# Order of the ScalarE work inside one attention step: exponential, probability-transpose evacuation and output copy

A Trainium2 kernel in raw Bass, reviewed for correctness before it was run.

## The reference

~~~python
import jax, jax.numpy as jnp
from jax import lax
import numpy as np
D_MODEL = 1024
BATCH = 1
SEQ = 1024
DEPTH = 1
ATT_HEADS = 8
ATT_HEAD_DIM = 64
ATT_WIDTH = ATT_HEADS * ATT_HEAD_DIM
Q_BLOCK = 128
CONV_WIDTH = 512
CONV_TAPS = 31
SC_WIDTH = 512
SC_TAPS = 3
N_BRANCH = 3
_IN_SIZES = (ATT_WIDTH, ATT_WIDTH, ATT_WIDTH, ATT_HEADS,
             CONV_WIDTH, CONV_WIDTH, SC_WIDTH, SC_WIDTH, SC_WIDTH)
IN_COLS = sum(_IN_SIZES)
IN_SPLITS = [sum(_IN_SIZES[:i + 1]) for i in range(len(_IN_SIZES) - 1)]
N_EXPERTS = 32
N_GROUPS = 8
EXPERTS_PER_GROUP = N_EXPERTS // N_GROUPS
TOP_K = 2
EXPERT_FF = 512
DISPATCH_BLOCK = 256
DEEPNORM_ALPHA = (2 * DEPTH) ** 0.25
DEEPNORM_BETA = (8 * DEPTH) ** -0.25
LN_EPS = 1e-5
kernel_name = "fox_conformer_shortconv_grouped_moe_deepnorm"
def layer_norm(x, g, b):
    xf = x.astype(jnp.float32)
    mu = jnp.mean(xf, axis=-1, keepdims=True)
    xc = xf - mu
    var = jnp.mean(xc * xc, axis=-1, keepdims=True)
    y = xc * lax.rsqrt(var + LN_EPS) * g.astype(jnp.float32) + b.astype(jnp.float32)
    return y.astype(x.dtype)
def causal_depthwise_conv(x, w):
    taps, chans = w.shape
    return lax.conv_general_dilated(
        x, w[:, None, :].astype(x.dtype), window_strides=(1,),
        padding=((taps - 1, 0),), dimension_numbers=("NWC", "WIO", "NWC"),
        feature_group_count=chans)
def fox_attention(q, k, v, f_logit):
    B, S, H, Dh = q.shape
    scale = Dh ** -0.5
    c = jnp.cumsum(jax.nn.log_sigmoid(f_logit.astype(jnp.float32)), axis=1)
    c = jnp.transpose(c, (0, 2, 1))
    q = jnp.transpose(q, (0, 2, 1, 3))
    k = jnp.transpose(k, (0, 2, 1, 3))
    v = jnp.transpose(v, (0, 2, 1, 3))
    outs = []
    for i in range(S // Q_BLOCK):
        lo, hi = i * Q_BLOCK, (i + 1) * Q_BLOCK
        qb = q[:, :, lo:hi]
        kb = k[:, :, :hi]
        vb = v[:, :, :hi]
        s = jnp.einsum("bhqd,bhkd->bhqk", qb, kb).astype(jnp.float32) * scale
        s = s + c[:, :, lo:hi, None] - c[:, :, None, :hi]
        mask = (lo + jnp.arange(Q_BLOCK))[:, None] >= jnp.arange(hi)[None, :]
        s = jnp.where(mask, s, -jnp.inf)
        p = jax.nn.softmax(s, axis=-1).astype(vb.dtype)
        outs.append(jnp.einsum("bhqk,bhkd->bhqd", p, vb))
    o = jnp.concatenate(outs, axis=2)
    return jnp.transpose(o, (0, 2, 1, 3)).reshape(B, S, H * Dh)
def hybrid_mixer(x, w_in, b_forget, conv_w, conv_b, conv_ln_g, conv_ln_b, sc_w,
                 w_branch, w_gate, b_gate, w_out):
    B, S, _ = x.shape
    z = x @ w_in
    q, k, v, f, glu_a, glu_g, sc_b, sc_c, sc_h = jnp.split(z, IN_SPLITS, axis=-1)
    shp = (B, S, ATT_HEADS, ATT_HEAD_DIM)
    br_att = fox_attention(q.reshape(shp), k.reshape(shp), v.reshape(shp), f + b_forget)
    u = glu_a * jax.nn.sigmoid(glu_g)
    u = causal_depthwise_conv(u, conv_w) + conv_b
    br_conv = jax.nn.silu(layer_norm(u, conv_ln_g, conv_ln_b))
    br_sc = sc_b * causal_depthwise_conv(sc_c * sc_h, sc_w)
    merged = None
    for n, br in enumerate((br_att, br_conv, br_sc)):
        gate = jax.nn.sigmoid(x @ w_gate[n] + b_gate[n])
        term = gate * (br @ w_branch[n])
        merged = term if merged is None else merged + term
    return merged @ w_out
def grouped_moe(x, w_router, b_router, w_up, w_down):
    B, S, D = x.shape
    T = B * S
    M = DISPATCH_BLOCK
    xt = x.reshape(T, D)
    logits = (xt @ w_router).astype(jnp.float32) + b_router.astype(jnp.float32)
    probs = jax.nn.softmax(logits, axis=-1).reshape(T, N_GROUPS, EXPERTS_PER_GROUP)
    vals, idx = lax.top_k(probs, TOP_K)
    best = jnp.argmax(vals.sum(-1), axis=-1)
    sel_vals = jnp.take_along_axis(vals, best[:, None, None], axis=1)[:, 0]
    sel_idx = jnp.take_along_axis(idx, best[:, None, None], axis=1)[:, 0] \
        + best[:, None] * EXPERTS_PER_GROUP
    gates = sel_vals / jnp.sum(sel_vals, axis=-1, keepdims=True)
    A = T * TOP_K
    e_flat = sel_idx.reshape(A).astype(jnp.int32)
    g_flat = gates.reshape(A)
    tok_flat = jnp.arange(A, dtype=jnp.int32) // TOP_K
    order = jnp.argsort(e_flat)
    e_sorted = e_flat[order]
    counts = jnp.bincount(e_flat, length=N_EXPERTS).astype(jnp.int32)
    padded = (counts + M - 1) // M * M
    pad_end = jnp.cumsum(padded)
    pad_start = pad_end - padded
    start = jnp.cumsum(counts) - counts
    dest = pad_start[e_sorted] + jnp.arange(A, dtype=jnp.int32) - start[e_sorted]
    n_blocks = (A + N_EXPERTS * (M - 1) + M - 1) // M
    P = n_blocks * M
    slot_tok = jnp.full((P,), T, jnp.int32).at[dest].set(tok_flat[order])
    slot_gate = jnp.zeros((P,), jnp.float32).at[dest].set(g_flat[order])
    block_expert = jnp.minimum(
        jnp.searchsorted(pad_end, jnp.arange(n_blocks, dtype=jnp.int32) * M, side="right"),
        N_EXPERTS - 1)
    x_pad = jnp.concatenate([xt, jnp.zeros((1, D), xt.dtype)], axis=0)
    xs = x_pad[slot_tok].reshape(n_blocks, M, D)
    def expert_block(args):
        xb, e = args
        a, g = jnp.split(xb @ w_up[e], 2, axis=-1)
        return (jax.nn.silu(g) * a) @ w_down[e]
    ys = lax.map(expert_block, (xs, block_expert)).reshape(P, D)
    out = jax.ops.segment_sum(ys * slot_gate[:, None].astype(ys.dtype), slot_tok,
                              num_segments=T + 1)[:T]
    return out.reshape(B, S, D)
def setup_inputs(seed: int = 0) -> dict:
    key = jax.random.key(seed)
    ks = jax.random.split(key, 24)
    f32 = jnp.float32
    L, D = DEPTH, D_MODEL
    nrm = lambda k, shape: jax.random.normal(k, shape, f32)
    x = nrm(ks[0], (BATCH, SEQ, D))
    w_in = nrm(ks[1], (L, D, IN_COLS)) * D ** -0.5
    b_forget = 3.0 + 0.1 * nrm(ks[2], (L, ATT_HEADS))
    conv_w = nrm(ks[3], (L, CONV_TAPS, CONV_WIDTH)) * CONV_TAPS ** -0.5
    conv_b = 0.02 * nrm(ks[4], (L, CONV_WIDTH))
    conv_ln_g = 1.0 + 0.02 * nrm(ks[5], (L, CONV_WIDTH))
    conv_ln_b = 0.02 * nrm(ks[6], (L, CONV_WIDTH))
    sc_w = nrm(ks[7], (L, SC_TAPS, SC_WIDTH)) * SC_TAPS ** -0.5
    w_branch = nrm(ks[8], (L, N_BRANCH, ATT_WIDTH, D)) * (ATT_WIDTH ** -0.5 * DEEPNORM_BETA)
    w_gate = nrm(ks[9], (L, N_BRANCH, D, D)) * D ** -0.5
    b_gate = 0.02 * nrm(ks[10], (L, N_BRANCH, D))
    w_out = nrm(ks[11], (L, D, D)) * (D ** -0.5 * DEEPNORM_BETA)
    ln1_g = 1.0 + 0.02 * nrm(ks[12], (L, D))
    ln1_b = 0.02 * nrm(ks[13], (L, D))
    w_up = nrm(ks[14], (L, N_EXPERTS, D, 2 * EXPERT_FF)) * D ** -0.5
    w_down = nrm(ks[15], (L, N_EXPERTS, EXPERT_FF, D)) * (EXPERT_FF ** -0.5 * DEEPNORM_BETA)
    ln2_g = 1.0 + 0.02 * nrm(ks[16], (L, D))
    ln2_b = 0.02 * nrm(ks[17], (L, D))
    w_router = nrm(ks[18], (D, N_EXPERTS)) * D ** -0.5
    b_router = 0.01 * nrm(ks[19], (N_EXPERTS,))
    return {"x": x, "w_in": w_in, "b_forget": b_forget, "conv_w": conv_w,
            "conv_b": conv_b, "conv_ln_g": conv_ln_g, "conv_ln_b": conv_ln_b,
            "sc_w": sc_w, "w_branch": w_branch, "w_gate": w_gate, "b_gate": b_gate,
            "w_out": w_out, "ln1_g": ln1_g, "ln1_b": ln1_b, "w_up": w_up,
            "w_down": w_down, "ln2_g": ln2_g, "ln2_b": ln2_b,
            "w_router": w_router, "b_router": b_router}
def reference(x, w_in, b_forget, conv_w, conv_b, conv_ln_g, conv_ln_b, sc_w,
              w_branch, w_gate, b_gate, w_out, ln1_g, ln1_b, w_up, w_down,
              ln2_g, ln2_b, w_router, b_router):
    for l in range(DEPTH):
        h = hybrid_mixer(x, w_in[l], b_forget[l], conv_w[l], conv_b[l], conv_ln_g[l],
                         conv_ln_b[l], sc_w[l], w_branch[l], w_gate[l], b_gate[l], w_out[l])
        x = layer_norm(DEEPNORM_ALPHA * x + h, ln1_g[l], ln1_b[l])
        m = grouped_moe(x, w_router, b_router, w_up[l], w_down[l])
        x = layer_norm(DEEPNORM_ALPHA * x + m, ln2_g[l], ln2_b[l])
    return x
_drawn_inputs = setup_inputs
def setup_inputs(seed=0):
    import zlib
    import numpy as np
    out = dict(_drawn_inputs(seed))
    spreads = {}
    factors = {'b_forget': 34.808,
     'conv_b': 3.859,
     'conv_ln_g': 4.329,
     'conv_ln_b': 7.729,
     'b_gate': 5.446,
     'ln2_g': 8.203,
     'ln2_b': 8.23}
    for name, (base, spread) in spreads.items():
        noise = np.random.default_rng([zlib.crc32(name.encode()), seed]).standard_normal(out[name].shape)
        drawn = base * np.exp(spread * noise) if base else spread * noise
        out[name] = __import__('jax').numpy.asarray(drawn.astype(out[name].dtype))
    for name, factor in factors.items():
        out[name] = (out[name] * factor).astype(out[name].dtype)
    return out
~~~

## The kernel before

This version passed the check below.

Parts that the change does not touch are left out, as marked.

~~~python
import numpy as np
import concourse.bass as bass
from concourse import mybir
from contextlib import ExitStack
FP32 = mybir.dt.float32
FP32R = mybir.dt.float32r
BF16 = mybir.dt.bfloat16
I32 = mybir.dt.int32
ALU = mybir.AluOpType
ACT = mybir.ActivationFunctionType
AX = mybir.AxisListType
P = 128
SEQ = 1024
D = 1024
KT = D // P
TT = SEQ // P
HALF = 512
HEADS, DH = 8, 64
W = 512
CT = W // P
CTAPS, STAPS = 31, 3
NBR = 3
# ... lines 23 to 25 left out
KC = 4
RING = 4
RING5 = 3
ROW_CONVW = 0
ROW_SCW = CTAPS
ROW_CONVB = ROW_SCW + STAPS
ROW_LNG = ROW_CONVB + 1
ROW_LNB = ROW_LNG + 1
ROW_BGATE = ROW_LNB + 1
ROWS = ROW_BGATE + NBR * D // W
NE, NG, EPG, TOPK = 32, 8, 4, 2
FF = 512
NBLK = NE + (SEQ * TOPK) // P
NB1 = NBLK + 1
NO_TOK, NO_ROW = 4 * SEQ, 8 * SEQ
UPT, DNT = D // P, FF // P
XT = UPT + DNT
RRAW, RSPL = 12, 6
ALPHA = 2.0 ** 0.25
EPS = 1e-5
MASKED = -1e30
KB = 1024
PASSES = 3
CONV_LINKS = CTAPS + STAPS
LN_D = 5
KINDS = ("g", "a", "c", "h", "b", "q", "k", "v")
COL = dict(g=G0, a=A0, c=C0, h=H0, b=B0, q=Q0, k=K0, v=V0)
NCH = 2 * len(KINDS)
RAW2 = 16 * CT * NCH // RING
def program(nc, x, w_in, b_forget, conv_w, conv_b, conv_ln_g, conv_ln_b, sc_w,
# ... lines 56 to 61 left out
    def sem(name):
        return ctx.enter_context(nc.semaphore(name))
    with ctx:
        ctx.enter_context(nc.sbuf_tensor("whole_map", [P, 207 * KB // 4], FP32))
# ... lines 66 to 100 left out
        AUG = DH + 2
# ... lines 102 to 186 left out
        ps = ctx.enter_context(nc.psum_tensor("ps", [P, 8, HALF], FP32))
        forget_d = nc.dram_tensor("forget_d", [HEADS, 2, 2, SEQ], FP32, kind="Internal").ap()
        conv_d = nc.dram_tensor("conv_d", [W, SEQ], FP32, kind="Internal").ap()
        sc_d = nc.dram_tensor("sc_d", [W, SEQ], FP32, kind="Internal").ap()
        x1_d = nc.dram_tensor("x1_d", [SEQ, D], FP32, kind="Internal").ap()
        y_d = nc.dram_tensor("y_d", [TOPK * SEQ, D], FP32, kind="Internal").ap()
# ... lines 193 to 445 left out
        def _(pe):
# ... lines 447 to 454 left out
            HALVES = ((0, 0, HALF), (1, HALF, 2 * HALF))
# ... lines 456 to 528 left out
                for k in range(nk):
                    for n, (v, p) in enumerate(((v_hi, pt_hi), (v_hi, pt_lo), (v_lo, pt_hi))):
                        last = nc.tensor.matmul(ps[:, 6, 0:2 * P], v[:, k, :], p[:, t // 2 % 2, k, :],
                                                start=k == 0 and n == 0, stop=k == nk - 1 and n == PASSES - 1)
                last.then_inc(o_ok, 1)
            def transpose_v(i, half):
                if half == 0:
                    pe.wait_ge(v_in, 16 * (i + 1))
                pe.wait_ge(v_l, 2 * i + half + 1)
                for k in range(KC):
                    kk = half * KC + k
                    last = nc.tensor.transpose(ps[:, 7, k * P:(k + 1) * P], vt_raw[:, kk * P:(kk + 1) * P], ident[:])
                last.then_inc(v_t, 1)
            def pe_step(i, g):
                scores(i, g)
                for lag, what in ((2, transpose_p), (3, attend)):
                    j, t = (i, g - lag) if g >= lag else (i - 1, g - lag + 2 * TT)
                    if (what is transpose_p or t % 2) and not (isinstance(j, int) and j < 0):
                        what(j, t)
                if g in (2, 3):
                    transpose_v(i, g - 2)
            for g in range(2 * TT):
                pe_step(0, g)
            with nc.tensor.Fori(1, HEADS // 2) as i:
                for g in range(2 * TT):
                    pe_step(i, g)
            last_pair = HEADS // 2 - 1
            attend(last_pair, 2 * TT - 3)
            transpose_p(last_pair, 2 * TT - 2)
            transpose_p(last_pair, 2 * TT - 1)
            attend(last_pair, 2 * TT - 1)
            for m in range(NBR):
                with nc.tensor.Fori(0, KT) as i:
                    for c in range(RING5):
                        pe.wait_ge(lo5, (m * KT + i) * RING5 + c + 1 + RING5)
                        if c == 0:
                            pe.wait_ge(gate_ok, m * KT + i + 1)
                        if c == 2:
                            pe.wait_ge(br_l, m + 1)
                            pe.wait_ge(merge_ok, m * KT + i + 1)
                        mh, ml = (xt_hi, xt_lo) if c < 2 else (br_hi, br_lo)
                        k0 = KC * c if c < 2 else 0
                        product(lambda h, n: ps[:, (0 if c < 2 else 2) + h, :],
                                [(lambda k, w=w: w[:, c, k - k0, :], lambda k, a, b, v=v: v[:, k, a:b])
                                 for w, v in ((w_hi, mh), (w_hi, ml), (w_lo, mh))],
                                range(k0, k0 + KC), HALVES, c != 1, (0, 1) if c else ()).then_inc(used5, 1)
            def project(t):
                pe.wait_ge(ms_l, t + 1)
                pe.wait_ge(y1_ok, t + 1)
                product(lambda h, n: ps[:, h, :],
                        [(lambda k, s=s: s[:, k, :], lambda k, a, b, v=v: v[:, k, a:b]) for s, v in ((ms_hi, wo_hi), (ms_hi, wo_lo), (ms_lo, wo_hi))],
                        range(KT), HALVES, True, (0, 1)).then_inc(y_mm, 1)
            def route(t):
                pe.wait_ge(x1_ok, t + 1)
                pe.wait_ge(rt_c, t + 1)
                for k in range(KT):
                    last = nc.tensor.transpose(tiles(4)[:, k, :], x1[:, k * P:(k + 1) * P], ident[:])
                last.then_inc(rt_t1, 1)
                pe.wait_ge(rt_c, t + 2)
                pe.wait_ge(lg_ok, t + 1)
                for k in range(KT):
                    last = nc.tensor.matmul(ps[:, 6, 0:NE], x1t[:, k, :], w_rt[:, k, :], start=k == 0, stop=k == KT - 1)
                last.then_inc(rt_mm, 1)
            pe.wait_ge(wo_l, KT)
            pe.wait_ge(merge_ok, NBR * KT + 1)
            pe.wait_ge(par6_in, 64)
            project(0)
            with nc.tensor.Fori(1, TT) as t:
                project(t)
                route(t - 1)
            route(TT - 1)
            pe.wait_ge(r_sel, 1)
            pe.wait_ge(r_const, 10)
            selv = sel_b[:].rearrange("p t e -> p (t e)")
            nc.tensor.matmul(ps[:, 0, 0:TT * NE], tri_b[:], selv, start=True, stop=True)
            nc.tensor.matmul(ps[:, 1, 0:TT * NE], one_b[:], selv, start=True, stop=True).then_inc(r_cnt, 1)
            pe.wait_ge(r_vals, 1)
            for k in range(TOPK):
                for t in range(TT):
                    last = nc.tensor.matmul(ps[:, 7, 0:3 * NB1], by_rank[:, k, t, :], vals[:, k, t].rearrange("p c b -> p (c b)"),
                                            start=k == 0 and t == 0, stop=k == TOPK - 1 and t == TT - 1)
            last.then_inc(r_tab, 1)
            def weights(n, s0, stat, s, banks, nk):
                pe.wait_ge(e_all, n + 1)
                sh, sl = stat
                for m, (st, w) in enumerate(((sh, e_hi), (sh, e_lo), (sl, e_hi))):
                    for h in range(2):
                        last = nc.tensor.matmul(ps[:, banks + h, :], st[:, s, :], w[:, s0 % RSPL, h * HALF:(h + 1) * HALF],
                                                start=s == 0 and m == 0, stop=s == nk - 1 and m == PASSES - 1)
                last.then_inc(e_used, 1)
            def transpose_x(b):
                pe.wait_ge(xg_in, 16 * (b + 1))
                for k in range(KT):
                    last = nc.tensor.transpose(tiles(4)[:, k, :], xg[:, k * P:(k + 1) * P], ident[:])
                last.then_inc(tx_ok, 1)
            def transpose_h(b):
                pe.wait_ge(hid_ok, b + 1)
                for k in range(DNT):
                    last = nc.tensor.transpose(ps[:, 6, k * P:(k + 1) * P], hid[:, k * P:(k + 1) * P], ident[:])
                last.then_inc(th_ok, 1)
            pe.wait_ge(r_done, 1)
            last_b = nc.tensor.value_load(last_i[0:1, 0:1], min_val=NE - 1, max_val=NBLK - 1)
            transpose_x(0)
            pe.wait_ge(xe_l, 1)
            for s in range(UPT):
                weights(s, s, (xe_hi, xe_lo), s, 0, UPT)
            transpose_x(1)
            with nc.tensor.Fori(1, last_b + 1) as b:
                pe.wait_ge(xe_l, b + 1)
                pe.wait_ge(hid_ok, b)
                for s in range(XT):
                    n = UPT + (b - 1) * XT + s
                    if s == UPT // 2:
                        transpose_h(b - 1)
                    if s == UPT:
                        transpose_x(b + 1)
                        pe.wait_ge(ht_l, b)
                        pe.wait_ge(ye_ok, b)
                    if s < UPT:
                        weights(n, UPT + s, (xe_hi, xe_lo), s, 0, UPT)
                    else:
                        weights(n, UPT + s, (ht_hi, ht_lo), s - UPT, 2, DNT)
            transpose_h(last_b)
            pe.wait_ge(ht_l, last_b + 1)
            pe.wait_ge(ye_ok, last_b + 1)
            for s in range(DNT):
                weights(UPT + last_b * XT + s, UPT + s, (ht_hi, ht_lo), s, 2, DNT)
        @block.scalar
        def _(act):
            act.sem_inc(gate_ok, 1)
            act.sem_inc(o_out, 1)
            act.sem_inc(rt_c, 1)
            act.sem_inc(ye_ok, 1)
            for t in range(TT):
                act.wait_ge(xt_t, t + 1)
                nc.scalar.activation(xt_hi[:, :, t * P:(t + 1) * P], tiles((t % 2) * 2), ACT.Copy).then_inc(xt_h, 1)
            act.wait_ge(wf_in, 32)
            nc.scalar.activation(wf_hi[:], wf_raw[:], ACT.Copy).then_inc(wf_h, 1)
            act.wait_ge(f_mm, 1)
            nc.scalar.activation(fz[:], flat(6)[0:HEADS, :], ACT.Identity, bias=bf[:]).then_inc(f_act, 1)
            act.wait_ge(f_act, 1)
            nc.scalar.activation(fe[:], fz[:], ACT.Abs).then_inc(f_act, 1)
            act.wait_ge(f_act, 2)
            nc.scalar.activation(fc[:], fe[:], ACT.Exp, scale=-1.0).then_inc(f_act, 1)
            act.wait_ge(f_act, 3)
            nc.scalar.activation(fe[:], fc[:], ACT.Ln, bias=1.0).then_inc(f_act, 1)
            act.sem_inc(evac[0], 1)
            def take_out(i, tile):
                kind, b = KINDS[tile], 2 * (tile % 2)
                if kind not in "gcqkv":
                    return
                act.wait_ge(w_used, i * NCH + 2 * tile + 2 + RING)
                if kind == "g":
                    ins = nc.scalar.activation(sg[:], flat(b), ACT.Sigmoid)
                elif kind == "c":
                    ins = nc.scalar.activation(cbuf[:], flat(b), ACT.Copy)
                else:
                    part = "qkv".index(kind)
                    ins = nc.scalar.activation(qkv[:, bass.ds(part * CT + i, 1), :].rearrange("p a n -> p (a n)"), flat(b), ACT.Copy,
                                               scale=DH ** -0.5 if kind == "q" else 1.0)
                ins.then_inc(evac[tile % 2], 1)
            with nc.scalar.Fori(0, CT) as i:
                for c in range(NCH):
                    act.wait_ge(raw_in[c % RING], i * (16 * NCH // RING) + 16 * (c // RING + 1))
                    act.wait_ge(w_used, i * NCH + c + 1)
                    nc.scalar.activation(w_hi[:, c % RING], w_raw[:, c % RING], ACT.Copy).then_inc(hi_ok, 1)
                    if c >= 3 and c % 2 == 1:
                        take_out(i, (c - 3) // 2)
                take_out(i, len(KINDS) - 1)
            act.wait_ge(ln_stats, 2 * TT)
            act.wait_ge(consts, 7)
            nc.scalar.activation(rstd3[:], aggr3[:, :, 1:2].rearrange("p t a -> p (t a)"), ACT.Sqrt, bias=eps[:]).then_inc(std3, 1)
            for t in range(TT):
                act.wait_ge(ln_t2, t + 1)
                for j in range(CT):
                    last = nc.scalar.activation(conv[:, j, t * P:(t + 1) * P], ps[:, bank3(t), j * P:(j + 1) * P], ACT.Silu,
                                                bias=cols[:, ROW_LNB, j:j + 1], scale=cols[:, ROW_LNG, j:j + 1])
                last.then_inc(ln_act, 1)
            def split_qk(head, u):
                act.wait_ge(qk_in, 48 * (head + 1))
                nc.scalar.activation(qk_hi[:, u], qk_raw[:], ACT.Copy).then_inc(qk_h, 1)
            def exponential(i, g):
                n, cut = i * 2 * TT + g, nkeys(g % TT) * P
                act.wait_ge(max_ok, n + 1)
                nc.scalar.activation(prob[:, g % 2, 0:cut], flat(2 * (g % 2))[:, 0:cut], ACT.Exp,
                                     bias=rmax[:, g % 2:g % 2 + 1], accum_out=rsum[:, g % 2:g % 2 + 1]).then_inc(exp_ok, 1)
            def split_pt(i, t):
                r = t % TT
                act.wait_ge(t_ok, i * 2 * TT + t + 1)
                nc.scalar.activation(pt_hi[:, t // 2 % 2, 0:nkeys(r), (r % 2) * P:(r % 2 + 1) * P], tiles(4)[:, 0:nkeys(r), :],
                                     ACT.Copy).then_inc(pt_h, 1)
            def output(i, t):
                u, r = t // TT, t % TT - 1
                act.wait_ge(o_ok, i * TT + (t + 1) // 2)
                nc.scalar.activation(qkv[u * DH:(u + 1) * DH, bass.ds(i, 1), r * P:(r + 2) * P].rearrange("p a n -> p (a n)"),
                                     ps[u * DH:(u + 1) * DH, 6, 0:2 * P], ACT.Copy).then_inc(o_out, 1)
            def split_v(i, half):
                act.wait_ge(v_t, 2 * i + half + 1)
                nc.scalar.activation(v_hi[:, half * KC:(half + 1) * KC, :], tiles(7, 1), ACT.Copy).then_inc(v_h, 1)
            def act_step(i, g, last_pair=False):
                for lag, what in ((2, split_pt), (0, exponential), (4, output)):
                    j, t = (i, g - lag) if g >= lag else (i - 1, g - lag + 2 * TT)
                    if (what is not output or t % 2) and not (isinstance(j, int) and j < 0):
                        what(j, t)
                if g in (2, 3):
                    split_v(i, g - 2)
                if g == 4:
                    split_qk(2 * i + 1, 1)
                if g == 12 and not last_pair:
                    split_qk(2 * i + 2, 0)
            act.wait_ge(conv_out, 16 * TT)
            split_qk(0, 0)
            for g in range(2 * TT):
                act_step(0, g)
            with nc.scalar.Fori(1, HEADS // 2 - 1) as i:
                for g in range(2 * TT):
                    act_step(i, g)
            for g in range(2 * TT):
                act_step(HEADS // 2 - 1, g, True)
            split_pt(HEADS // 2 - 1, 2 * TT - 2)
            output(HEADS // 2 - 1, 2 * TT - 3)
            split_pt(HEADS // 2 - 1, 2 * TT - 1)
            output(HEADS // 2 - 1, 2 * TT - 1)
            for m in range(NBR):
                if m == 0:
                    act.wait_ge(o_out, HEADS * TT // 2 + 1)
                else:
                    act.wait_ge(used5, m * KT * RING5 + RING5)
                src = (qkv[:, 0:CT, :], br_raw[:], br_raw[:])[m]
                if m > 0:
                    act.wait_ge(br_in, 16 * m)
                nc.scalar.activation(br_hi[:], src, ACT.Copy).then_inc(br_h, 1)
                with nc.scalar.Fori(0, KT) as i:
                    for c in range(RING5):
                        n = (m * KT + i) * RING5 + c
                        act.wait_ge(raw_in[c], RAW2 + 16 * (m * KT + i + 1))
                        act.wait_ge(used5, n + 1)
                        nc.scalar.activation(w_hi[:, c], w_raw[:, c], ACT.Copy).then_inc(hi5, 1)
                    act.wait_ge(used5, (m * KT + i) * RING5 + 2 + RING5)
                    act.wait_ge(merge_ok, m * KT + i + 1)
                    bias = cols[:].rearrange("p r j -> p (r j)")[:, bass.ds(i + (ROW_BGATE + 2 * m) * CT, 1)]
                    nc.scalar.activation(gate_s[:], flat(0), ACT.Sigmoid, bias=bias).then_inc(gate_ok, 1)
            def split_ms(t):
                nc.scalar.activation(ms_hi[:], merged[:, :, bass.ds(t * P, P)], ACT.Copy).then_inc(ms_h, 1)
            def norm6(t):
                act.wait_ge(ln6, LN_D * t + 3)
                nc.scalar.activation(stat[:, 0, 14:15], stat[:, 0, 13:14], ACT.Sqrt, bias=eps[:]).then_inc(std6, 1)
                act.wait_ge(ln6, LN_D * (t + 1))
                nc.scalar.activation(y1[:], y1[:], ACT.Identity, bias=stat[:, 0, 15:16], scale=stat[:, 0, 14:15]).then_inc(z6, 1)
            def copy_x1t(t):
                act.wait_ge(rt_t1, t + 1)
                nc.scalar.activation(x1t[:], tiles(4), ACT.Copy).then_inc(rt_c, 1)
            for k in range(KT):
                act.wait_ge(wo_in[k % 4], 16 * (k // 4 + 1))
                if k == 0:
                    act.wait_ge(used5, NBR * KT * RING5 + RING5)
                nc.scalar.activation(wo_hi[:, k, :], wo_raw[:, k % 4, :], ACT.Copy).then_inc(wo_h, 1)
            act.wait_ge(merge_ok, NBR * KT + 1)
            split_ms(0)
            act.wait_ge(y_mm, 1)
            split_ms(1)
            norm6(0)
            with nc.scalar.Fori(1, TT - 1) as t:
                act.wait_ge(y_mm, t + 1)
                split_ms(t + 1)
                copy_x1t(t - 1)
                norm6(t)
            copy_x1t(TT - 2)
            norm6(TT - 1)
            copy_x1t(TT - 1)
            act.wait_ge(r_exp, 1)
            nc.scalar.activation(prb[:], rt_t[:], ACT.Exp).then_inc(r_exp, 1)
            def split_first(s):
                act.wait_ge(first_in[s], 16)
                act.wait_ge(e_used, s + 1)
                nc.scalar.activation(e_hi[:, s % RSPL, :], e_first[:, s, :], ACT.Copy).then_inc(e_h, 1)
            def split(b, s):
                act.wait_ge(eraw_in[s], 16 * b)
                act.wait_ge(e_used, UPT + (b - 1) * XT + s + 1)
                nc.scalar.activation(e_hi[:, (UPT + s) % RSPL, :], e_raw[:, s, :], ACT.Copy).then_inc(e_h, 1)
            def split_x(b):
                act.wait_ge(tx_ok, b + 2)
                nc.scalar.activation(xe_hi[:], tiles(4), ACT.Copy).then_inc(xe_h, 1)
            def silu(b, n_up):
                act.wait_ge(e_used, n_up + RSPL)
                nc.scalar.activation(sil[:], ps[:, 1, :], ACT.Silu).then_inc(sil_ok, 1)
            def split_h(b):
                act.wait_ge(th_ok, b + 1)
                nc.scalar.activation(ht_hi[:], tiles(6, 1), ACT.Copy).then_inc(ht_h, 1)
            def result(b1, extra=0):
                act.wait_ge(e_used, UPT + b1 * XT + RSPL - extra)
                if not isinstance(b1, int):
                    act.wait_ge(ye_out, 16 * (b1 - 1))
                nc.scalar.activation(ye[:], flat(2), ACT.Copy, scale=gate_tab[:, bass.ds(b1 - 1, 1)]).then_inc(ye_ok, 1)
            def step(b):
                for s in range(XT):
                    split(b, s)
                    if s == 3 and (not isinstance(b, int) or b > 1):
                        result(b - 1)
                    if s == 7:
                        split_h(b - 1)
                silu(b, UPT + (b - 1) * XT + UPT)
                split_x(b + 1)
            for s in range(4):
                split_first(s)
            act.wait_ge(r_done, 1)
            tail = nc.scalar.value_load(tail_i[0:1, 0:1], min_val=NE - 3, max_val=NBLK - 3)
            split_x(0)
            for s in range(4, UPT):
                split_first(s)
            silu(0, UPT)
            split_x(1)
            step(1)
            step(2)
            with nc.scalar.Fori(3, tail + 3) as b:
                step(b)
            for s in range(DNT):
                split(tail + 3, s)
            result(tail + 2)
            split_h(tail + 2)
            result(tail + 3, UPT)
            for t in range(TT):
                st = stat[:, t % 2, :]
                act.wait_ge(ln9, LN_D * t + 3)
                nc.scalar.activation(st[:, 14:15], st[:, 13:14], ACT.Sqrt, bias=eps[:]).then_inc(std9, 1)
                act.wait_ge(ln9, LN_D * (t + 1))
                nc.scalar.activation(comb[:, t, :], comb[:, t, :], ACT.Identity, bias=stat[:, t % 2, 15:16],
                                     scale=stat[:, t % 2, 14:15]).then_inc(z9, 1)
        @block.vector
        def _(dve):
            def col(row, j):
                return cols[:].rearrange("p r j -> p (r j)")[:, bass.ds(j + row * CT, 1)]
            class Chain:
                def __init__(self, s, start=0):
                    self.s, self.start, self.n = s, start, 0
                def __call__(self, ins):
                    ins.then_inc(self.s, 1)
                    self.wait()
                def wait(self):
                    self.n += 1
                    dve.wait_ge(self.s, self.start + self.n)
            dve.sem_inc(lo_ok, RING)
            dve.sem_inc(evac[1], 1)
            dve.sem_inc(v_l, 1)
            dve.sem_inc(sc_out, 16)
            dve.sem_inc(pt_l, 1)
            dve.sem_inc(lo5, RING5)
            dve.sem_inc(merge_ok, 1)
            dve.sem_inc(y1_ok, 1)
            dve.sem_inc(lg_ok, 1)
            dve.sem_inc(e_l, RRAW)
            for t in range(TT):
                dve.wait_ge(xt_h, t + 1)
                cut = xt_hi[:, :, t * P:(t + 1) * P]
                nc.vector.tensor_tensor(xt_lo[:, :, t * P:(t + 1) * P], tiles((t % 2) * 2), cut, ALU.subtract).then_inc(xt_l, 1)
            dve.wait_ge(wf_h, 1)
            nc.vector.tensor_tensor(wf_lo[:], wf_raw[:], wf_hi[:], ALU.subtract).then_inc(wf_l, 1)
            dve.wait_ge(cols_t, 1)
            nc.vector.tensor_copy(cols[:], ps[:, 4, 0:CT * ROWS].rearrange("p (j r) -> p r j", j=CT)).then_inc(cols_ok, 1)
            link = Chain(f_dve)
            dve.wait_ge(f_act, 4)
            link(nc.vector.scalar_tensor_tensor(fz[:], fz[:], 0.0, fe[:], ALU.min, ALU.subtract))
            link(nc.vector.memset(fe[:], 1.0))
            link(nc.vector.tensor_tensor_scan(fc[:], fe[:], fz[:], 0.0, ALU.mult, ALU.add))
            link(nc.vector.tensor_scalar(fz[:], fc[:], -1.0, None, ALU.mult))
            dve.wait_ge(cols_ok, 1)
            dve.wait_ge(pads, 2)
            def take_out(i, tile, link):
                kind, b = KINDS[tile], 2 * (tile % 2)
                if kind not in "ahb":
                    return
                dve.wait_ge(w_used, i * NCH + 2 * tile + 2 + RING)
                if kind == "a":
                    dve.wait_ge(evac[0], i * 4 + 2)
                    nc.vector.tensor_tensor(upad[:, CTAPS - 1:], flat(b), sg[:], ALU.mult).then_inc(evac[tile % 2], 1)
                    dve.wait_ge(evac[1], i * 4 + 2)
                elif kind == "h":
                    dve.wait_ge(evac[0], i * 4 + 3)
                    nc.vector.tensor_tensor(hpad[:, STAPS - 1:], flat(b), cbuf[:], ALU.mult).then_inc(evac[tile % 2], 1)
                    dve.wait_ge(evac[1], i * 4 + 3)
                    link(nc.vector.tensor_scalar(scacc[:], hpad[:, 0:SEQ], col(ROW_SCW, i), None, ALU.mult))
                    for j in range(1, STAPS):
                        link(nc.vector.scalar_tensor_tensor(scacc[:], hpad[:, j:j + SEQ], col(ROW_SCW + j, i), scacc[:], ALU.mult, ALU.add))
                else:
                    dve.wait_ge(sc_out, 16 * i + 16)
                    nc.vector.tensor_tensor(sc1[:], flat(b), scacc[:], ALU.mult).then_inc(evac[tile % 2], 1)
            with nc.vector.Fori(0, CT) as i:
                link = Chain(conv_chain, i * CONV_LINKS)
                dst = conv[:, bass.ds(i, 1), :].rearrange("p a n -> p (a n)")
                taps = list(range(CTAPS))
                for c in range(NCH):
                    dve.wait_ge(hi_ok, i * NCH + c + 1)
                    nc.vector.tensor_tensor(w_lo[:, c % RING], w_raw[:, c % RING], w_hi[:, c % RING], ALU.subtract).then_inc(lo_ok, 1)
                    if c >= 3 and c % 2 == 1:
                        take_out(i, (c - 3) // 2, link)
                    if c >= 5:
                        for j in taps[:3]:
                            if j == 0:
                                link(nc.vector.tensor_scalar(dst, upad[:, 0:SEQ], col(ROW_CONVW, i), col(ROW_CONVB, i), ALU.mult, ALU.add))
                            else:
                                link(nc.vector.scalar_tensor_tensor(dst, upad[:, j:j + SEQ], col(ROW_CONVW + j, i), dst, ALU.mult, ALU.add))
# ... lines 930 to 949 left out
            def normalize(i, g):
# ... lines 951 to 955 left out
                nc.vector.tensor_scalar(cut, cut, rinv[:, g % 2:g % 2 + 1], None, ALU.mult).then_inc(norm_ok, 1)
            def split_pt(i, t):
                r = t % TT
                dve.wait_ge(pt_h, i * 2 * TT + t + 1)
# ... lines 960 to 965 left out
            def dve_step(i, g):
                for lag, what in ((0, maximum), (1, normalize), (2, split_pt)):
                    j, t = (i, g - lag) if g >= lag else (i - 1, g - lag + 2 * TT)
                    if not (isinstance(j, int) and j < 0):
                        what(j, t)
                if g in (2, 3):
                    split_v(i, g - 2)
# ... lines 973 to 977 left out
            normalize(HEADS // 2 - 1, 2 * TT - 1)
            split_pt(HEADS // 2 - 1, 2 * TT - 2)
            split_pt(HEADS // 2 - 1, 2 * TT - 1)
            for m in range(NBR):
                dve.wait_ge(br_h, m + 1)
# ... lines 983 to 1061 left out
            V = nc.vector
# ... lines 1063 to 1200 left out
_INS = ["x", "w_in", "b_forget", "conv_w", "conv_b", "conv_ln_g", "conv_ln_b", "sc_w", "w_branch", "w_gate",
        "b_gate", "w_out", "ln1_g", "ln1_b", "w_up", "w_down", "ln2_g", "ln2_b", "w_router", "b_router"]
def kernel(**inputs):
# ... lines 1204 to 1207 left out
    args = [nc.dram_tensor(n, a.shape, mybir.dt.from_np(a.dtype), kind="ExternalInput").ap() for n, a in arrays.items()]
    out = nc.dram_tensor("out_0", (1, SEQ, D), FP32, kind="ExternalOutput").ap()
# ... lines 1210 to 1212 left out
~~~

## The change

Each attention step on ScalarE handles three pipeline stages: the softmax exponential of query block `g`, the high-part copy of the transposed probabilities of block `g-2`, and the output copy of block `g-4`. The change issues the exponential first. It heads the longest dependency chain (maximum, exponential, normalize, transpose), so VectorE can start normalizing sooner. The older stages then drain behind it, with their semaphores and buffers unchanged.

~~~diff
--- before.py
+++ after.py
@@ -725,9 +725,9 @@
             def split_v(i, half):
                 act.wait_ge(v_t, 2 * i + half + 1)
                 nc.scalar.activation(v_hi[:, half * KC:(half + 1) * KC, :], tiles(7, 1), ACT.Copy).then_inc(v_h, 1)
             def act_step(i, g, last_pair=False):
-                for lag, what in ((2, split_pt), (0, exponential), (4, output)):
+                for lag, what in ((0, exponential), (2, split_pt), (4, output)):
                     j, t = (i, g - lag) if g >= lag else (i - 1, g - lag + 2 * TT)
                     if (what is not output or t % 2) and not (isinstance(j, int) and j < 0):
                         what(j, t)
                 if g in (2, 3):
~~~

## The check

The check is the build for the chip, then a run in the instruction-level simulator with its race detector on. The run must end, and the outputs must be finite and agree with the reference within bounds. The ways it can end:

A. it passes
B. a data race: two accesses to the same memory (SBUF, PSUM or DRAM) that nothing orders, a PSUM bank conflict among them
C. a semaphore race: a wait that different increments can meet, or an increment or clear that is not ordered with a wait and can change what the wait sees
D. deadlock or hang: instructions wait on each other for ever, whether the build finds the cycle, the simulator stops, or the run times out
E. NaN or inf turns up in an output or on the way
F. wrong values: finite, but they differ from the reference by more than the check allows
G. a read of memory that was never written or still holds another tile's data, or an access out of bounds
H. the build refuses the kernel: no space, an operand or instruction that the hardware rules do not allow, or a check of the builder such as low-precision accumulation
I. the chip stops the program with an error

## The review, before the run

The change reorders instructions on one in-order queue. The questions are which waits protected later instructions only by coming first, and whether any cycle appears.

**`prob`, two slots (highest risk).**
- Writer: `exponential(i, g)` writes `prob[:, g % 2, 0:cut]`. Its only wait is `act.wait_ge(max_ok, n + 1)`.
- VectorE then scales the slot in place in `normalize`. PE reads it in `transpose_p` into `tiles(4)`, which ends in the `t_ok` count.
- The slot's previous owner is block `g-2`, so `exponential(g)` must follow `transpose_p(g-2)`.
- Before the change, `split_pt(g-2)` ran first and waited on `t_ok >= i*2*TT + (g-2) + 1`. That wait was the guard on reuse.
- Now, ahead of `exponential(g)`, ScalarE has only waited in step `g-1` for `split_pt(g-3)`, which is `t_ok >= i*2*TT + g - 2`. That is one transpose short.

**Whether `max_ok` covers it.**
- `pe_step(i, g)` issues `scores(i, g)` first, then `transpose_p(g-2)`, then `attend(g-3)`.
- `maximum(g)` needs `scores(g)`, which comes before `transpose_p(g-2)` on PE. In-order completion on PE therefore gives nothing.
- On VectorE, `maximum(g)` follows `normalize(g-2)` and `split_pt(g-3)` of step `g-1`. `max_ok` therefore covers the in-place scaling and the `rsum` read, but not PE's read of the slot.

**Concrete case, pair 0, g = 2.**
- PE issues `scores(0,2)`, then `transpose_p(0)` reading `prob[:, 0]`.
- VectorE runs `maximum(2)` as soon as the scores land, and raises `max_ok` to 3.
- ScalarE has waited for no `t_ok` at all: steps 0 and 1 skip `split_pt` because `j < 0`. It writes `prob[:, 0, 0:cut]` while the transposes of block 0 may still be reading.
- The same holds for every later `g`. At a pair boundary, `exponential(i, 0)` runs against `transpose_p(i-1, 14)`.

**Other waits that might close it.**
- `output(g-5)` in the previous step needs `o_ok` from an `attend` in PE step `g-2`, which is too early.
- `split_v` in steps 2 and 3 waits for `v_t` from PE step 2 or 3. For `g = 4` that covers transposes through block 1, while block 2 is needed.
- `split_qk` waits on a DMA only.
- The one remaining escape is a `t_ok` wait inside the elided body of `maximum`. The old order made such a wait unnecessary.

**Deadlock.** `exponential(g)` needs `scores(g)`. PE reaches that after step `g-1`, which needs `pt_h`/`pt_l` of block `g-4` and `norm_ok` of block `g-3`. ScalarE supplied its share in step `g-2`. VectorE's `split_pt(g-2)` waits on `pt_h` after `maximum(g)`, so moving the copy behind the exponential closes no cycle.

**Semaphore counts.** Every instruction still increments the same semaphore once, and all thresholds are unchanged. The epilogue after the last pair is unchanged.

**PSUM.** The exponential reads banks 0 to 3, `split_pt` reads banks 4 and 5, and `output` reads bank 6. Reading `tiles(4)` still follows `t_ok`. The next transpose into those banks comes after the split of the block before it.

**`pt_hi`.** Slot `t // 2 % 2` was last read by `attend(t-3)` for even `t`, in PE step `t`. `t_ok` for `t` comes from step `t+2`. Safe, as before.

**`rmax`.** The reader is `exponential(g)` after `max_ok`. Its reuse is not affected by the move.

**Numerics, shapes and first reads.** All operands are unchanged. If the clobber really lands, block `g-2` is transposed with some unnormalized exponentials of block `g`. The values stay finite but are wrong. An ordering detector should object before any comparison of outputs.

**Least trusted place:** the write `prob[:, g % 2, 0:cut]` in `exponential`, against PE's read in `transpose_p(g-2)`. The architecture page of the Trainium skill says engines run in parallel and are ordered only by semaphores, and no semaphore now connects these two.

A 5%, B 87%, C 1%, D 2%, E 1%, F 3%, G 1%, H 0%, I 0%.

Forecast: B.

## The result

The version failed with a data race.

~~~text
RaceCondition: Single-core race (core 0)
WRITE(prob_86) without proper synchronization with prior op READ(prob_86) which is PE instruction #1729, but this WRITE is only synchronized with PE instructions through #1728.
Prior Instruction I-1863 :  PE Matmult wait:S[pt_l]>=1 out=[dt.float32@ps_set+2048:[[4096, 128], [1, 128]]] in=[dt.float32@ident_74_set:[[128, 128], [1, 128]], dt.float32@prob_86_set:[[2048, 128], [1, 128]]] start_tensor_calc=True stop_tensor_calc=True is_transpose=True tile_size=(128, 128) tile_position=(0, 0) 
Current Instruction I-3622 : ACT Activation wait:S[max_ok]>=3 out=[dt.float32@prob_86_set:[[2048, 128], [1, 512]], dt.float32@rsum_82_set:[[2, 128], [1, 1]]] in=[dt.float32@ps_set:[[4096, 128], [1, 512]], dt.float32@rmax_81_set:[[2, 128], [1, 1]], 1, 0] func=ActivationFunctionType.Exp  update:S[exp_ok]++1
~~~

## The repair

A later version passed the same check. Against the failing version:

~~~diff
--- before.py
+++ after.py
@@ -720,19 +720,19 @@
             def output(i, t):
                 u, r = t // TT, t % TT - 1
                 act.wait_ge(o_ok, i * TT + (t + 1) // 2)
                 nc.scalar.activation(qkv[u * DH:(u + 1) * DH, bass.ds(i, 1), r * P:(r + 2) * P].rearrange("p a n -> p (a n)"),
                                      ps[u * DH:(u + 1) * DH, 6, 0:2 * P], ACT.Copy).then_inc(o_out, 1)
             def split_v(i, half):
                 act.wait_ge(v_t, 2 * i + half + 1)
                 nc.scalar.activation(v_hi[:, half * KC:(half + 1) * KC, :], tiles(7, 1), ACT.Copy).then_inc(v_h, 1)
             def act_step(i, g, last_pair=False):
-                for lag, what in ((0, exponential), (2, split_pt), (4, output)):
+                for lag, what in ((4, output), (2, split_pt), (0, exponential)):
                     j, t = (i, g - lag) if g >= lag else (i - 1, g - lag + 2 * TT)
                     if (what is not output or t % 2) and not (isinstance(j, int) and j < 0):
                         what(j, t)
                 if g in (2, 3):
                     split_v(i, g - 2)
                 if g == 4:
                     split_qk(2 * i + 1, 1)
                 if g == 12 and not last_pair:
                     split_qk(2 * i + 2, 0)
~~~

## Why

**The fault.** `prob` has two slots. `exponential(i, g)` writes `prob[:, g % 2, 0:cut]`, and its only wait is `act.wait_ge(max_ok, n + 1)`. The slot's previous owner is the block two steps back, and that block's last reader is PE, in `transpose_p`.

With `n = i * 2 * TT + g`, block `n-2` is known to be transposed once `t_ok` reaches `n-1`. In the old order `split_pt(g-2)` came first and waited for `t_ok` at `i * 2 * TT + (g-2) + 1`, which is exactly `n-1`. That wait was written so that `tiles(4)` could be read, but it also guarded reuse of `prob`. In the changed order the latest `t_ok` wait ahead of the exponential comes from the step before, at `n-2`. That is one transposed block short.

**How the message comes about.**
- `wait:S[max_ok]>=3` gives `n = 2`, so pair 0 and `g = 2`. The output `prob_86_set` at offset 0 is slot 0.
- The prior instruction is a transpose out of `prob_86_set` at offset 0. Its output offset of 2048 is four banks of 512 words, the start of `tiles(4)`. Its wait `pt_l>=1` is met by the preset `dve.sem_inc(pt_l, 1)`. This fits the first transpose of block 0.
- On PE, `pe_step(0, 2)` issues `scores(0, 2)` and then `transpose_p(0, 0)`. `max_ok` reaches ScalarE through the maximum, which needs the scores; its body is left out. This fits "only synchronized with PE instructions through #1728" with the read at #1729. The body of `scores` is left out, so the numbers are not counted here.
- Steps 0 and 1 of pair 0 issue no `split_pt`, because `j < 0`. ScalarE has therefore waited for no `t_ok` when `exponential(0, 2)` is issued. The first reuse of a slot is the first conflict.

**The repair.** The deciding line is `for lag, what in ((4, output), (2, split_pt), (0, exponential)):`, and within it the place of `split_pt` ahead of `exponential`. The wait for `t_ok` at `n-1` again stands before the write in ScalarE's in-order stream. At a pair boundary `split_pt(i-1, 14)` again precedes `exponential(i, 0)`. This is a cure: the write now waits for the very reads it would have overwritten.

Moving `output` to the front has nothing to do with the fault. The version before the change ran `split_pt`, `exponential`, `output` and passed. The repaired version runs `output`, `split_pt`, `exponential` and passed. What both share, and the failing version lacks, is `split_pt` before `exponential`.

Keeping the exponential first would need its own guard, such as `act.wait_ge(t_ok, n - 1)` from the third block on (not run).

**What the evidence does not settle.** The message names one unordered pair. No run shows whether a later trip also conflicts, though the arithmetic is the same for every block from 2 on. No run shows whether the outputs would have been wrong, or what any of the three orders costs in time.

## On a chip

Nothing in the code shown would make the chip hold the exponential back until the transposes of block `g-2` have read the slot, and the Trainium skill's architecture page says that engines run in parallel and that unsynchronised access to the same memory is a real hazard. If the write lands while PE still reads, block `g-2` is transposed with some raw exponentials of block `g`, and the attention output is silently wrong. In practice PE may often finish first, since `normalize(g-2)` precedes `maximum(g)` on VectorE; no run on a chip is shown.

## The review in hindsight

The review forecast the right letter and named the first conflicting pair: the write of `prob[:, 0]` in `exponential(0, 2)` against the transposes of block 0.

The deciding step was to ask which waits protected a later instruction only by standing ahead of it. The review then put a number on the loss: "That is one transpose short." It closed the obvious escape by following `max_ok` back to PE, noting that `scores(g)` stands before `transpose_p(g-2)`, so in-order completion gives nothing. The tool's "through #1728" against #1729 says the same.

It also tested `o_ok`, `v_t` and the DMA wait in `split_qk` as substitutes, and each came out too early or unrelated. The one hedge, a possible `t_ok` wait inside the left-out body of `maximum`, was marked as open. The run shows that no such ordering covered the reported pair.

The phrase "no semaphore now connects these two" holds for the two accesses: no semaphore puts this write after that read. `max_ok` does order ScalarE behind PE, but not as far as that read, as the review's own earlier bullets state.

## What to carry to other kernels

When work on one engine is reordered, list every wait in the moved piece and ask which later instructions relied on it, beyond the instruction it was written for. For each buffer with N slots, take every reader of the block N steps back and find the wait that puts the new write after it, with its threshold as a number. A wait on a semaphore that traces back to another engine covers that engine at most up to the latest of its instructions that the waits ahead of the increment reach, directly or through other engines, so check whether the reader stands before or after that point in its program.
